# A change to a kernel

A Trainium2 kernel in raw Bass. Each change is traced through the code before it is run; then its result is given, and at the end why.

## The inputs

From the reference program:

~~~python
D_MODEL = 1024
BATCH = 1
SEQ = 256
DEPTH = 2
N_EVEN = (DEPTH + 1) // 2
N_ODD = DEPTH // 2
DN_ALPHA = (2.0 * DEPTH) ** 0.25
DN_BETA = (8.0 * DEPTH) ** -0.25
LN_EPS = 1e-5
NEG = -1e30
Q_BLOCK = 128
GM_WIDTH = D_MODEL // 2
GM_GROUPS = 4
GM_GROUP_DIM = GM_WIDTH // GM_GROUPS
GM_CHUNK = 128
MLA_HEADS = 8
MLA_NOPE = 64
MLA_ROPE = 32
MLA_V = 64
MLA_Q_RANK = D_MODEL // 4
MLA_KV_RANK = D_MODEL // 8
ROPE_BASE = 10000.0
AB_IN = 2 * GM_WIDTH + MLA_Q_RANK + MLA_KV_RANK + MLA_ROPE
AB_MIX = GM_WIDTH + MLA_HEADS * MLA_V
AB_SPLITS = (GM_WIDTH, 2 * GM_WIDTH, 2 * GM_WIDTH + MLA_Q_RANK,
             2 * GM_WIDTH + MLA_Q_RANK + MLA_KV_RANK)
NSA_HEADS = 16
NSA_GROUPS = 2
NSA_HPG = NSA_HEADS // NSA_GROUPS
NSA_DH = 64
NSA_CMP_LEN = 32
NSA_CMP_STRIDE = 16
NSA_CMP_HIDDEN = 256
NSA_SEL_LEN = 64
NSA_TOPK = 8
NSA_SEL_QBLOCK = 64
NSA_WINDOW = 512
NSA_BRANCHES = 3
NSA_KV = NSA_GROUPS * NSA_DH
C_MIX = NSA_HEADS * NSA_DH
NSA_FORCE = 1e4
MOE_GROUPS = 4
TOP_K = 2
def setup_inputs(seed=0):
    out = dict(first_inputs(seed))
    for name, value in second_inputs(seed + 1).items():
        if name != "x":
            out[name + "_2"] = value
    return out
def setup_inputs(seed=0):
    import zlib
    import numpy as np
    out = dict(_drawn_inputs(seed))
    spreads = {}
    factors = {'ab_gm_ln_b': 3.218,
     'ab_mla_q_norm': 4.335,
     'c_gate_b': 2.726,
     'mlstm_b_i_2': 45.608,
     'mlstm_norm_w_2': 3.019,
     'norm_xattn_w_2': 8.0,
     'norm_mem_w_2': 3.113,
     'norm_final_w_2': 8.411}
    for name, (base, spread) in spreads.items():
        noise = np.random.default_rng([zlib.crc32(name.encode()), seed]).standard_normal(out[name].shape)
        drawn = base * np.exp(spread * noise) if base else spread * noise
        out[name] = __import__('jax').numpy.asarray(drawn.astype(out[name].dtype))
    for name, factor in factors.items():
        out[name] = (out[name] * factor).astype(out[name].dtype)
    return out
~~~

## The kernel

This version passes the check below. Parts that the changes do not touch are left out, as marked.

~~~python
import math
from contextlib import ExitStack
import numpy as np
import concourse.bass as bass
from concourse import mybir
F32 = mybir.dt.float32
F32R = mybir.dt.float32r
I32 = mybir.dt.int32
U32 = mybir.dt.uint32
ALU = mybir.AluOpType
ACT = mybir.ActivationFunctionType
AX_X = mybir.AxisListType.X
P = 128
TOK = 256
TT = TOK // P
D = 1024
# ... lines 17 to 21 left out
DEPTH = 2
# ... lines 23 to 25 left out
class Signal:
    def __init__(self, sem):
        self.sem, self.count, self.base = sem, 0, 0
# ... lines 29 to 31 left out
    def at(self, n):
        assert n > 0
        return self.sem, self.base + n
    def now(self):
        return self.sem, self.count
# ... lines 37 to 87 left out
def idle_products(c, pe, n, bank):
    for _ in range(n):
        c.nc.tensor.matmul(c.psum[:, bank, 0:TOK], c.ident[:, :], c.mask[:, :], start=True, stop=True)
# ... lines 91 to 97 left out
class Core:
    def __init__(self, nc, ctx):
        self.nc, self.ctx = nc, ctx
        self.signals = {}
# ... lines 102 to 115 left out
    def new_sem(self, name):
        return self.ctx.enter_context(self.nc.semaphore(name))
    def sig(self, name):
        if name not in self.signals:
            self.signals[name] = Signal(self.new_sem(name))
        return self.signals[name]
    def link(self, eng, ins):
        name = {self.nc.vector: "dve", self.nc.scalar: "act", self.nc.gpsimd: "pool"}[eng]
        s = self.sig(f"{name}_step")
        ins.then_inc(*s.up())
        eng.wait_ge(*s.now())
    def dve(self, ins):
        self.link(self.nc.vector, ins)
    def act(self, ins):
# ... lines 130 to 135 stand in the diff
        total = (4 if pool else 3) * self.ended[pool]
        @self.block.tensor
        def _(pe):
            pe.drain().then_inc(*s.up())
            pe.wait_ge(s.sem, total)
        @self.block.scalar
        def _(act):
            act.drain().then_inc(*s.up())
            act.wait_ge(s.sem, total)
        @self.block.vector
        def _(dve):
            dve.drain().then_inc(*s.up())
            dve.wait_ge(s.sem, total)
        if pool:
            @self.block.gpsimd
            def _(pool):
                pool.drain().then_inc(*s.up())
                pool.wait_ge(s.sem, total)
        for x in self.signals.values():
            x.base = x.count
def constants(c):
# ... lines 157 to 160 left out
    c.S, c.S_rounded = c.sb_twice("scores", [P, 2, 8, TOK])
    c.PT, c.PT_rounded = c.sb_twice("probs_turned", [P, 2, 512])
    c.diag = c.PT[:, :, :].rearrange("p j (t n) -> p j t n", n=P)[:, :, 0:TT]
    c.scaled = c.S[:, :, :, :].rearrange("p a b t -> p (a b t)")[:, 0:TT * D].rearrange("p (t d) -> p t d", d=D)
# ... lines 165 to 169 left out
    c.gain, c.bias = c.sb("gain", [P, D]), c.sb("bias", [P, D])
# ... lines 171 to 180 left out
    def _(pool):
# ... lines 182 to 186 left out
        nc.gpsimd.affine_select(out=c.ident[:, :], in_=c.ident[:, :], compare_op=ALU.not_equal, fill=1.0,
                                base=0, pattern=[[-1, P]], channel_multiplier=1)
        nc.gpsimd.affine_select(out=c.tri01[:, :], in_=c.tri01[:, :], compare_op=ALU.is_ge, fill=0.0,
                                base=0, pattern=[[1, P]], channel_multiplier=-1)
        nc.gpsimd.affine_select(out=c.mask[:, :], in_=c.mask[:, :], compare_op=ALU.is_ge, fill=NEG,
                                base=P, pattern=[[-1, TOK]], channel_multiplier=1)
    primed = c.sig("first_word_ready")
    @c.block.vector
    def _(dve):
        nc.vector.memset(c.recip[:, 0:1], 0.0).then_inc(*primed.up())
    @c.block.scalar
    def _(act):
        act.dma_start(c.x[:, :, :], c.arg["x"][0].rearrange("(t p) d -> p t d", p=P)).then_inc(*x_landed.up(16))
        act.wait_ge(*primed.now())
        nc.scalar.activation(c.recip[:, 0:1], c.recip[:, 0:1], ACT.Copy)
        act.wait_ge(*x_landed.now())
# ... lines 203 to 206 left out
    def _(pool):
        for dst, src in items:
            pool.dma_start(dst, src, allow_slow_non_contiguous=True).then_inc(*landed.up(16))
# ... lines 210 to 212 left out
    def _(act):
        for dst, src in items:
            act.dma_start(dst, src, allow_slow_non_contiguous=True).then_inc(*landed.up(16))
        act.wait_ge(*landed.now())
def bcast(v, n=P):
    return v.partition_broadcast(n)
def transpose_stage(c, groups, join=True, before=None, first_bank=0, needs=None, name="blocks"):
    nc = c.nc
    turned, copied = c.sig(f"{name}_turned"), {"act": c.sig(f"{name}_copied_act"), "dve": c.sig(f"{name}_copied_dve"),
# ... lines 222 to 224 left out
    def _(pe):
        for g, (ins, dst, who) in enumerate(groups):
# ... lines 227 to 230 left out
            if g >= 8:
                w0 = groups[g - 8][2]
                pe.wait_ge(*copied[w0].at(sum(x[2] == w0 for x in groups[:g - 7])))
            for i, a in enumerate(ins):
                last = nc.tensor.transpose(c.psum[0:a.shape[1], (g + first_bank) % 8, i * P:(i + 1) * P], a, c.ident[:, :])
            last.then_inc(*turned.up())
    def copies(eng, name, copy):
        for g, (ins, dst, who) in enumerate(groups):
# ... lines 239 to 246 left out
            eng.wait_ge(*turned.at(g + 1))
            copy(dst, src).then_inc(*copied[name].up())
    @c.block.scalar
    def _(act):
        copies(act, "act", lambda d, s: nc.scalar.activation(d, s, ACT.Copy))
    @c.block.vector
    def _(dve):
        copies(dve, "dve", nc.vector.tensor_copy)
    if join:
        c.join()
def split_copy(c, name, eng, dst, src, ready, high, done):
# ... lines 258 to 261 left out
    else:
        done_now = done.up()
        eng.wait_ge(high.sem, high.base + done.count - done.base)
        c.nc.vector.tensor_tensor(lo, src, hi.bitcast(F32), ALU.subtract).then_inc(*done_now)
def rows_to_columns(c, src, dst, n, join=True):
# ... lines 267 to 276 left out
def norm_stage(c, items, join=True, done=None):
# ... lines 278 to 299 left out
    def _(act):
        for j, it in enumerate(items):
            n = it["src"].shape[1]
            act.wait_ge(*have_stats.at(j + 1))
            nc.scalar.activation(c.rstd[:, j, 0:n, :], c.var[:, j, 0:n, :], ACT.Sqrt).then_inc(*have_rstd.up())
# ... lines 305 to 318 left out
                    last = nc.vector.scalar_tensor_tensor(dst, dst, r, it["bias"], ALU.mult, ALU.add)
# ... lines 320 to 341 left out
    def _(act):
        if landed is not None:
            act.wait_ge(*landed)
        for t in range(TT):
            junk = c.psum[:, 4 * j + 2 * t:4 * j + 2 * t + 2, :].rearrange("p a b -> p (a b)")
            nc.scalar.activation(junk, src[:, t, :], ACT.Square, accum_out=c.stats[:, j, t, 0:1])
        act.drain().then_inc(*summed.up())
    @c.block.vector
    def _(dve):
        if landed is not None:
            dve.wait_ge(*landed)
        for t in range(TT):
            nc.vector.tensor_tensor(y[:, t, :], src[:, t, :], gain, ALU.mult)
        dve.wait_ge(*summed.now())
        nc.vector.tensor_scalar(var, ss, 1.0 / D, RMS_EPS, ALU.mult, ALU.add).then_inc(*rooted.up())
    @c.block.scalar
    def _(act):
        act.wait_ge(*rooted.now())
        nc.scalar.activation(r, var, ACT.Sqrt).then_inc(*rooted.up())
    @c.block.vector
    def _(dve):
        dve.wait_ge(*rooted.now())
        inverse_root(c, r, var, c.newton[:, 0:TT, :])
        for t in range(TT):
            nc.vector.tensor_scalar(c.diag[:, j, t, :], c.ident[:, :], c.rstd[:, j, t, :], None, ALU.mult)
        dve.drain().then_inc(*ready.up())
def rms_columns(c, parts, join=True):
    nc = c.nc
    turned, high, done = c.sig("rms_turned"), c.sig("rms_high"), c.sig("rms_split")
# ... lines 371 to 373 left out
    def _(pe):
        for g, (j, y, dst, k0, t) in enumerate(groups):
            pe.wait_ge(*c.sig(f"rms_diagonal_{j}").now())
            for i in range(4):
                last = nc.tensor.matmul(c.psum[:, bank(g), i * P:(i + 1) * P], y[:, t, (k0 + i) * P:(k0 + i + 1) * P],
                                        c.diag[:, j, t, :], start=True, stop=True)
            last.then_inc(*turned.up())
    def copies(eng, which, copy):
# ... lines 382 to 390 left out
    def _(act):
        copies(act, 0, lambda d, s: nc.scalar.activation(d, s, ACT.Copy))
    @c.block.vector
    def _(dve):
        copies(dve, 1, nc.vector.tensor_copy)
    if join:
        c.join()
def rms_steps(c, src, gain, y, landed, ready, junk):
# ... lines 399 to 406 left out
    def scale(dve):
# ... lines 408 to 423 left out
def half_norm_steps(c, h, gain, landed, ready):
# ... lines 425 to 437 left out
    def scale(dve):
# ... lines 439 to 456 left out
def column_steps(c, j, y, dst, banks, first):
    nc = c.nc
    turned, high, done = c.sig("rms_turned"), c.sig("rms_high"), c.sig("rms_split")
# ... lines 460 to 514 left out
class RowsByHalves(Rows):
    def multiply(self, c, pe, pair):
        columns = c.sig("rms_split")
# ... lines 518 to 563 left out
class Step:
    def __init__(self, who, run):
        self.who, self.run = who, run
def split(eng, name, tiles):
    for tile in tiles:
        if tile.s is not None and name not in tile.split_by:
# ... lines 570 to 578 left out
    def _(act):
        split(act, "act", tiles)
    @c.block.vector
    def _(dve):
        split(dve, "dve", tiles)
def projection(c, jobs, join=True, then=None):
    taken = {"act": c.sig("results_taken_act"), "dve": c.sig("results_taken_dve")}
# ... lines 586 to 600 left out
    def takes(eng, name):
        for job in order:
# ... lines 603 to 609 left out
            if job.who == name:
                eng.wait_ge(*job.ready)
                job.take(job.out(c, j % 4)).then_inc(*taken[name].up())
    @c.block.scalar
    def _(act):
        takes(act, "act")
    @c.block.vector
    def _(dve):
        takes(dve, "dve")
# ... lines 619 to 622 left out
def attention(c, batches, n, dv, q, k, v, out, scale, bias, paired=True, causal=True, gated=None, join=True, ahead=(), weight=None, then=None, between={}, third=None, idle=0, begin=None):
# ... lines 624 to 628 left out
    S = c.S[:, :, :, :].rearrange("p a (h b) t -> p (a h) b t", h=2)
    neg_max, row_sum = (x[:, :, :].rearrange("p a (h b) -> p (a h) b", h=2) for x in (c.neg_max, c.row_sum))
    scored, scaled, maxed = c.sig("scores_ready"), c.sig("scores_scaled"), c.sig("maxima_ready")
    probs, turned, copied = c.sig("probs_ready"), c.sig("probs_turned"), c.sig("turned_probs_copied")
    pv_group, written = c.sig("pv_group_done"), c.sig("outputs_written")
    for x in (scored, scaled, maxed, probs, turned, copied, pv_group, written):
        x.base = x.count
# ... lines 636 to 638 left out
    units = [(j, h) for j in range(len(batches)) for h in range(quads)]
# ... lines 640 to 649 left out
    def _(pe):
        def scores(u):
            (j, h), nk = units[u], kts[units[u][0]] * P
            t, b = batches[j]
            if u >= 2:
                pe.wait_ge(*scaled.at(u - 1))
# ... lines 656 to 659 left out
        def turn(g):
            u, blocks = groups[g]
            pe.wait_ge(*probs.at(g + 1))
            if g >= 2:
                pe.wait_ge(*copied.at(g - 1))
# ... lines 665 to 667 left out
            last.then_inc(*turned.up())
        def pv(g):
# ... lines 670 to 672 left out
            pe.wait_ge(*copied.at(g + 1))
            if u >= 2:
                pe.wait_ge(*written.at(u - 1))
# ... lines 676 to 702 left out
    def _(act):
# ... lines 704 to 719 left out
        for u in range(len(units)):
            mine = of_unit[u]
            more = len(of_unit[u + 1]) if gated is None and u + 1 < len(units) else 0
            for x, g in enumerate(mine):
                act.wait_ge(*turned.at(g + 1))
                if g >= PTS:
                    act.wait_ge(*pv_group.at(g - PTS + 1))
                nc.scalar.activation(PT[g % PTS], c.psum[:, 4 + g % 2, :], ACT.Copy).then_inc(*copied.up())
                for part in range(x * more // len(mine), (x + 1) * more // len(mine)):
                    exps(u + 1, part)
            if u == len(units) // 2 - 1:
                split(act, "act", ahead[1:])
    @c.block.vector
    def _(dve):
        def finish(u):
            j, h = units[u]
# ... lines 736 to 741 left out
            if u >= 2:
                dve.wait_ge(*written.at(u - 1))
# ... lines 744 to 749 left out
            if paired:
# ... lines 751 to 756 left out
            nc.vector.tensor_tensor(dst, o, rr, ALU.mult).then_inc(*written.up())
            if then is not None:
                then(dve, t, b, h, written)
        def prepare(u):
            (j, h) = units[u]
            (t, b), nk = batches[j], kts[j] * P
            dve.wait_ge(*scored.at(u + 1))
            if u >= 4:
                dve.wait_ge(*turned.at(last_group[u - 4]))
            sc = c.psum[:, 2 * (u % 2):2 * (u % 2) + 2, :].rearrange("p a (b k) -> p (a b) k", b=2)[:, :, 0:nk]
            dst = S[:, u % 4, :, 0:nk]
            if gated is not None and nk == TOK:
                for i in range(4):
                    last = nc.vector.tensor_tensor_reduce(dst[:, i, :], sc[:, i, :], gated[0](t, nk)[:, i, :], scale, 0.0,
                                                          ALU.mult, ALU.add, row_sum[:, u % 4, i:i + 1])
                dve.drain().then_inc(*scaled.up())
                dve.wait_ge(*scaled.now())
                dve.drain().then_inc(*probs.up(len(of_unit[u])))
            elif gated is not None:
                nc.vector.scalar_tensor_tensor(dst, sc, scale, gated[0](t, nk), ALU.mult, ALU.mult).then_inc(*scaled.up())
                dve.wait_ge(*scaled.now())
                nc.vector.tensor_reduce(row_sum[:, u % 4, :], dst, AX_X, ALU.add).then_inc(*probs.up(len(of_unit[u])))
            elif signs[u] < 0:
                for i in range(4):
                    nc.vector.tensor_tensor_reduce(dst[:, i, :], sc[:, i, :], bias(t, h, nk)[:, i, :], -scale, 3e38,
                                                   ALU.add, ALU.min, neg_max[:, u % 4, i:i + 1])
                dve.drain().then_inc(*scaled.up())
                maxed.up()
                dve.drain().then_inc(maxed.sem, 1)
            else:
                if bias is None:
                    nc.vector.tensor_scalar(dst, sc, scale, None, ALU.mult).then_inc(*scaled.up())
                else:
                    nc.vector.scalar_tensor_tensor(dst, sc, scale, bias(t, h, nk), ALU.mult, ALU.add).then_inc(*scaled.up())
                dve.wait_ge(*scaled.now())
                nc.vector.tensor_reduce(neg_max[:, u % 4, :], dst, AX_X, ALU.max, negate=True).then_inc(*maxed.up())
        for x in range(len(units) + 3):
            if x < len(units):
# ... lines 795 to 801 stand in the diff
    if join:
        c.join()
GM_W, GM_G = 512, 4
MLA_H, MLA_NOPE, MLA_ROPE, MLA_V = 8, 64, 32, 64
MLA_QK = MLA_NOPE + MLA_ROPE
MLA_QR, MLA_KVR = 256, 128
ROPE_BASE = 10000.0
def causal_bias(c):
    def bias(t, h, nk):
        m = c.mask[:, TOK - nk:TOK]
        return m.unsqueeze(1).broadcast_to([P, 4, nk])
    return bias
# ... lines 814 to 818 left out
def post_norm(c, columns=True):
    done = c.sig("rows_normed")
    landed = c.sig("norm_params_landed").now()
    @c.block.vector
    def _(dve):
        dve.wait_ge(*landed)
    norm_stage(c, [dict(src=c.x[:, :, :], dst=c.x[:, :, :], kind="ln", eps=LN_EPS, gain=c.gain[:, :],
                        bias=c.bias[:, :])], join=False, done=done)
    if columns:
# ... lines 828 to 834 stand in the diff
        for t in range(TT):
            c.nc.vector.bn_stats(c.bn[:, t, h, :], c.x[:, t, h * 512:(h + 1) * 512])
    return run
ROUTER_DVE = (6, 7)
def norm_in_columns(c, halves_seen=1, rows_later=False):
# ... lines 840 to 845 left out
    normed_act, normed_dve, turned = c.sig("router_rows_normed_act"), c.sig("router_rows_normed_dve"), c.sig("router_rows_turned")
    columns_act, columns_dve, done = c.sig("router_columns_act"), c.sig("router_columns_dve"), c.sig("rows_normed")
    halves = [slice(0, 512), slice(512, D)]
    @c.block.tensor
    def _(pe):
        idle_products(c, pe, 10 if halves_seen else 15, 4)
        for g in range(KD // 2):
            pe.wait_ge(*normed_act.at(g // 2 + 1))
            pe.wait_ge(*normed_dve.at(g // 2 + 1))
            for j in range(2):
                for t in range(TT):
                    k = 2 * g + j
                    last = nc.tensor.transpose(c.psum[:, 4 + g, (2 * j + t) * P:(2 * j + t + 1) * P],
                                               c.scaled[:, t, k * P:(k + 1) * P], c.ident[:, :])
            last.then_inc(*turned.up())
# ... lines 861 to 863 left out
    def _(act):
# ... lines 865 to 867 left out
        for cols in halves:
            nc.scalar.activation(c.scaled[:, 0, cols], c.x[:, 0, cols], ACT.Identity, bias=shift[:, 0, :], scale=rstd[:, 0, :]).then_inc(*normed_act.up())
        act.wait_ge(*landed)
        for k in range(KD):
            if k not in ROUTER_DVE:
                act.wait_ge(*turned.at(k // 2 + 1))
                nc.scalar.activation(c.xT[:, k, :], column(k), ACT.Identity, bias=c.bias_columns[:, k:k + 1],
                                     scale=c.gain_columns[:, k:k + 1]).then_inc(*columns_act.up())
    def both_rows(dve):
        for t in range(TT):
            nc.vector.scalar_tensor_tensor(c.x[:, t, :], centred[:, t, :], rstd[:, t, :], c.bias[:, :], ALU.mult, ALU.add).then_inc(*done.up())
    @c.block.vector
    def _(dve):
# ... lines 881 to 894 left out
        for cols in halves:
            nc.vector.tensor_scalar(c.scaled[:, 1, cols], c.x[:, 1, cols], rstd[:, 1, :], shift[:, 1, :], ALU.mult, ALU.add).then_inc(*normed_dve.up())
        centre(0)
        centre(1)
        for k in ROUTER_DVE:
            dve.wait_ge(*turned.at(k // 2 + 1))
# ... lines 901 to 922 left out
def ab_mixer(c, cat, ctx, ahead):
# ... lines 924 to 964 left out
    def _(dve):
        for i in range(half):
            f = float(np.exp(np.float32(-math.log(ROPE_BASE)) * np.float32(i) / np.float32(half), dtype=np.float32))
            nc.vector.memset(freq[:, i:i + 1], f)
        nc.vector.memset(vrow[:, :, MLA_H * MLA_V:], 0.0)
        dve.drain()
# ... lines 971 to 1092 left out
    projection(c, jobs, join=False)
# ... lines 1094 to 1098 left out
    attention(c, [(t, 0) for t in range(TT)], MLA_H, MLA_V, ahead=ahead(),
# ... lines 1100 to 1102 left out
              scale=MLA_QK ** -0.5, bias=causal_bias(c), paired=False)
NSA_H, NSA_G, NSA_D = 16, 2, 64
NSA_HPG = NSA_H // NSA_G
CMP_LEN, CMP_STRIDE, CMP_HID = 32, 16, 256
NCMP = TOK // CMP_STRIDE - CMP_LEN // CMP_STRIDE + 1
# ... lines 1108 to 1110 left out
def nsa_mixer(c, cat, ctx, ahead):
# ... lines 1112 to 1141 left out
    def _(pool):
# ... lines 1143 to 1150 left out
        c.pool(nc.gpsimd.affine_select(out=own_block[:, :], in_=own_block[:, :], compare_op=ALU.is_ge, fill=0.0,
                                       base=0, pattern=[[-NCMP, NSA_HPG]], channel_multiplier=1))
        nc.gpsimd.affine_select(out=own_block[:, :], in_=own_block[:, :], compare_op=ALU.is_ge, fill=0.0,
                                base=NCMP - 1, pattern=[[NCMP, NSA_HPG]], channel_multiplier=-1)
# ... lines 1155 to 1162 left out
    at = lambda i: C_MIX + i * NSA_KV
# ... lines 1164 to 1196 left out
    queries = [Cols(parts, w_in, j * 256, 256, "dve" if j % 2 else "act",
                    (dve_copy if j % 2 else act_copy)(qT[:, 2 * j:2 * j + 2, :])) for j in range(4)]
# ... lines 1199 to 1237 left out
    def _(act):
        act.wait_ge(c.ring.used, c.cmp_tile)
        nc.scalar.activation(hid[:, :, :], c.psum[:, 0:2, 0:NSA_G * NCMP], ACT.Gelu_apprx_tanh)
        for m in range(2):
            nc.scalar.activation(hid_stack[:, m].rearrange("p g (h n) -> p g h n", n=NCMP),
                                 c.psum[:, 2 + m, 0:NSA_G * NCMP].rearrange("p (g n) -> p g n", g=NSA_G).unsqueeze(2).broadcast_to(
                                     [P, NSA_G, NSA_HPG, NCMP]), ACT.Gelu_apprx_tanh)
        act.drain().then_inc(*squashed.up())
        act.wait_ge(*built.at(3))
        nc.scalar.activation(gates[:, :, :], gates[:, :, :], ACT.Sigmoid)
    scored, softened, keyed = c.sig("cmp_scores"), c.sig("cmp_probs"), c.sig("cmp_keys")
    exped, in_exp = c.sig("cmp_exp"), c.sig("cmp_centred")
    turned, copied, out_ready, valued = c.sig("cmp_turned"), c.sig("cmp_copied"), c.sig("cmp_out"), c.sig("cmp_values")
# ... lines 1251 to 1265 left out
    def _(pe):
        pe.wait_ge(*keyed.at(1))
        for t in range(TT):
            for p in range(NSA_H // 2):
                last = nc.tensor.matmul(c.psum[:, t, 2 * p * NCMP:2 * p * NCMP + P], qT[:, p, t * P:(t + 1) * P],
                                        kc[:, 2 * p // NSA_HPG, :], start=True, stop=True)
            last.then_inc(*scored.up())
# ... lines 1273 to 1291 left out
    def _(act):
        act.wait_ge(*in_exp.at(1))
        nc.scalar.activation(sc[:, :, :, :], sc[:, :, :, :], ACT.Exp).then_inc(*exped.up())
# ... lines 1295 to 1311 left out
    def _(act):
        for t in range(TT):
            act.wait_ge(*out_ready.at(2 * t + 1))
            nc.scalar.activation(oc[:, t, 0:512], c.psum[:, 2 * t, :], ACT.Copy).then_inc(*taken_act.up())
    @c.block.vector
    def _(dve):
        for t in range(TT):
            dve.wait_ge(*turned.at(t + 1))
            nc.vector.tensor_copy(pcT[:, t].rearrange("p g q -> p (g q)"), c.psum[0:stack, 4 + t, 0:TOK]).then_inc(*copied.up())
        for t in range(TT):
            dve.wait_ge(*out_ready.at(2 * t + 2))
            nc.vector.tensor_copy(oc[:, t, 512:], c.psum[:, 2 * t + 1, :]).then_inc(*taken_dve.up())
# ... lines 1324 to 1327 left out
        at = (branch + 1) * 16 + g * 8 + 4 * h
# ... lines 1329 to 1331 left out
        at = slice(g * 512 + h * 256, g * 512 + (h + 1) * 256)
# ... lines 1333 to 1358 left out
    gate_squashed, hidden_ready, added = c.sig("gate_squashed"), c.sig("hidden_ready"), c.sig("chunk_added")
    columns = c.sig("rms_split")
# ... lines 1361 to 1506 left out
    def _(dve):
        dve.wait_ge(*c.sig("router_params_landed").now())
        dve.wait_ge(*ready.at(1))
        if again is not None:
            m = again.shape[2]
            nc.vector.tensor_tensor(again, c.psum[:, 0:TT, 0:m], br[:, 0:m].unsqueeze(1).broadcast_to([P, TT, m]), ALU.add)
        c.dve(nc.vector.tensor_tensor(logits, c.psum[:, 0:TT, 0:n], br.unsqueeze(1).broadcast_to([P, TT, n]), ALU.add))
# ... lines 1514 to 1528 left out
        self.window_low, self.turned = c.sig("window_low_ready"), c.sig("hidden_turned")
# ... lines 1530 to 1533 left out
        self.base = {x: x.count for x in self.halves + (self.window_low, self.windowed, self.rows_act, self.rows_dve, self.rows_turned)}
# ... lines 1535 to 1608 left out
        before = q - HIGHS if q >= HIGHS else q - HIGHS + 3 * self.chunks - self.per
# ... lines 1610 to 1751 left out
SLOTS = 2 * TOK
# ... lines 1753 to 1771 left out
        self.gate_made, self.rows_taken, self.turned = c.sig("small_gate_made"), c.sig("small_rows_taken"), c.sig("small_turned")
        self.squash_done, self.hidden_ready, self.written = c.sig("small_squashed"), c.sig("small_hidden"), c.sig("small_written")
# ... lines 1774 to 1776 left out
        self.base = {x: x.count for x in self.each}
# ... lines 1778 to 1790 left out
    def by_width(self, eng, x, i, small, wide, count=None):
# ... lines 1792 to 2004 left out
    def _(act):
        if ready is not None:
            act.wait_ge(*ready)
        nc.scalar.activation(high, rows, ACT.Copy).then_inc(*rounded.up())
# ... lines 2009 to 2012 left out
def sparse_experts(c, n, chunks, unroll, narrow, rows, oh, pw, gate, up, down, outT, alpha, ctx, params=(), meanwhile=None, rows_low=None, join=True):
# ... lines 2014 to 2044 left out
    def _(pool):
        c.pool(nc.gpsimd.iota(iota_i, pattern=[[1, SLOTS]], base=0, channel_multiplier=0))
        nc.gpsimd.tensor_copy(iota, iota_i).then_inc(*iotas.up())
        nc.gpsimd.memset(xg[:, :, SLOTS:], 0.0)
        if params:
            pool.wait_ge(*c.sig("rows_normed").now())
            pool.wait_ge(*c.sig("router_columns_act").now())
# ... lines 2052 to 2115 left out
    hidden_ready, written = c.sig("hidden_ready"), c.sig("expert_written")
# ... lines 2117 to 2141 left out
    def landed(pe, tile, i):
        q = tile % RING
        sem, count = full(tile)
# ... lines 2145 to 2149 left out
    def by_width(eng, x, i, body):
        e = x + unroll * i
        count = eng.value_load(cnt_i[0:1, bass.ds(e, 1)], min_val=0, max_val=TOK)
# ... lines 2153 to 2167 left out
    def _(act):
        act.wait_ge(*spread_turned.now())
        nc.scalar.activation(spread[:, 0:2, :].rearrange("p s t -> p (s t)"), c.psum[:, 6, :], ACT.Copy).then_inc(spread_act.sem, 1)
        first_high(act, 0)
        for k in (1, 3, 4, 5, 7):
            act.wait_ge(*gathered.at(k + 1))
            nc.scalar.activation(xg[:, k, 0:SLOTS], c.psum[:, k, :], ACT.Copy)
            if k == 1:
                first_high(act, 1)
    @c.block.vector
    def _(dve):
        dve.wait_ge(*spread_turned.now())
        nc.vector.tensor_copy(spread[:, 2:4, :].rearrange("p s t -> p (s t)"), c.psum[:, 7, :]).then_inc(spread_dve.sem, 1)
        for k in (0, 2, 6):
            dve.wait_ge(*gathered.at(k + 1))
            nc.vector.tensor_copy(xg[:, k, 0:SLOTS], c.psum[:, k, :])
            if k < 6:
                first_low(dve, k // 2)
    c.join()
    @c.block.tensor
    def _(pe):
        pe.wait_ge(*weighed.now())
        for s in range(SLOTS // P):
            ss = slice(s * P, (s + 1) * P)
            for t in range(TT):
                last = nc.tensor.matmul(c.psum[:, 7, s:s + 1], GW[:, t, ss], c.ones[:, 0:1], start=(t == 0), stop=(t == TT - 1))
        last.then_inc(*slots_summed.up())
# ... lines 2195 to 2199 left out
        def _(pe):
            small.tensor(pe)
        @c.block.scalar
        def _(act):
            small.scalar(act)
        @c.block.vector
        def _(dve):
            small.vector(dve, take_slot_weights)
    def split_streams():
        wide_x = xw[:, 0, :, :]
        @c.block.tensor
        def _(pe):
            for e in range(n):
                by_width(pe, 0, e, lambda w: way.tensor(pe, e, lambda: pe.wait_ge(*nth(written, e, 0, 0)), spare) if w == narrow
                         else way.wide_tensor(pe, e, wide_x, spare))
        @c.block.scalar
        def _(act):
            o = offset(act, 0, 0)
            way.window_high(act, 0, o)
            for e in range(n):
                here, o = o, offset(act, 0, e + 1) if e + 1 < n else None
                following = None if o is None else (lambda: way.window_high(act, e + 1, o))
                by_width(act, 0, e, lambda w: way.scalar(act, e, gate_squashed, following) if w == narrow
                         else way.wide_scalar(act, e, here, wide_x, written, hidden_ready, gate_squashed, following, spare))
        @c.block.vector
        def _(dve):
            nc.vector.memset(outT[:, 0, 0:1], 0.0).then_inc(written.sem, 1)
# ... lines 2227 to 2247 left out
    rows_low = xg_rounded[:, :, :].rearrange("p k s -> p (k s)")[:, 0:SLOTS // P * D].rearrange("p (s h d) -> p s h d", h=2, d=512)
    mixed, slots_turned = c.sig("experts_mixed"), c.sig("slots_turned")
# ... lines 2250 to 2253 left out
    def _(pe):
# ... lines 2255 to 2262 left out
        def mix(s):
            for t in range(TT):
# ... lines 2265 to 2270 left out
                if s == SLOTS // P - 1:
                    last.then_inc(*mixed.up())
# ... lines 2273 to 2279 left out
    def _(act):
        for g in range(2 * (SLOTS // P)):
            s, h = g // 2, g % 2
            act.wait_ge(*slots_turned.at(g + 1))
            nc.scalar.activation(rows_high[:, s, h, :], c.psum[:, 4 + g % 4, :], ACT.Copy, scale=slot_w[:, s:s + 1]).then_inc(*slots_high.up())
    @c.block.vector
    def _(dve):
# ... lines 2287 to 2291 left out
        for t in range(TT):
            dve.wait_ge(*mixed.at(t + 1))
            nc.vector.scalar_tensor_tensor(c.x[:, t, :], c.x[:, t, :], alpha, c.psum[:, 2 * t:2 * t + 2, :].rearrange("p h n -> p (h n)"),
                                           ALU.mult, ALU.add).then_inc(*c.sig("chunk_added").up())
# ... lines 2296 to 2307 left out
    def _(pool):
        c.nc.gpsimd.memset(wr[:, :, n:], 0.0).then_inc(*c.sig("router_padded").up())
    return wr, br
def route_hier(c, layer, params, ctx):
# ... lines 2312 to 2327 left out
    def _(pool):
        nc.gpsimd.iota(iota_i[:, :], pattern=[[1, 8]], base=0, channel_multiplier=0).then_inc(*iotas.up())
    @c.block.vector
    def _(dve):
        nc.vector.memset(g8[:, :, :], -3e38)
        dve.wait_ge(*iotas.now())
        nc.vector.tensor_copy(iota[:, :], iota_i[:, :])
        dve.drain()
    parts, rows_low = split_rows(c, c.x[:, :, :], c.sig("rows_normed").at(2))
# ... lines 2337 to 2370 left out
    def _(act):
        act.wait_ge(*c.sig("router_centred").at(1))
        nc.scalar.activation(eg[:, :, :], eg[:, :, :], ACT.Exp)
        nc.scalar.activation(behind[:, :, :], behind[:, :, :], ACT.Exp)
        act.drain().then_inc(*exped.up())
# ... lines 2376 to 2386 left out
    return oh, (pw, weigh, weights), parts, rows_low
def hier_moe(c, layer, router, meanwhile):
    nc, arg = c.nc, c.arg
    router_params, ctx = router
    with ctx:
        oh, pw, parts, rows_low = route_hier(c, layer, router_params, ctx)
        one = lambda v: (lambda e, j: v[bass.ds(e, 1)].rearrange("a p k f -> (a p) k f"))
        sparse_experts(c, MOE_G * MOE_E, 1, 6, 128, parts, oh, pw,
                       one(arg["moe_w_gate"][layer].rearrange("e (p k) f -> e p k f", p=P)),
                       one(arg["moe_w_up"][layer].rearrange("e (p k) f -> e p k f", p=P)),
                       one(arg["moe_w_down"][layer].rearrange("e (p k) f -> e p k f", p=P)),
                       None, DN_ALPHA, ctx,
# ... lines 2399 to 2405 stand in the diff
Z_V, Z_O, Z_IF, Z_GLU = 2 * ML_W, 3 * ML_W, 4 * ML_W, 4 * ML_W + 2 * ML_H
Z_FQ = Z_GLU + 2 * CF_W
Z_FF = Z_FQ + 3 * FX_W
def pre_norm(c, gain, idle):
    junk = c.S[:, 1, :, :].rearrange("p k t -> p (k t)").rearrange("p (t d) -> p t d", t=TT)
    nc, blocks = c.nc, {"pe": c.block.tensor, "act": c.block.scalar, "dve": c.block.vector}
    @c.block.scalar
    def _(act):
        nc.scalar.activation(c.var[:, 3, 0, :], c.ones[:, 0:1], ACT.Sqrt)
    @c.block.tensor
    def _(pe):
        idle_products(c, pe, idle, 0)
    for step in rms_steps(c, c.x, gain, c.scaled, c.sig("gain_landed").now(), lambda: c.sig("gain_landed").now(), junk) + \
            column_steps(c, 0, c.scaled, c.xs, (4, 5, 6, 7), 0):
# ... lines 2420 to 2436 left out
    flat, at = c.S[:, :, :, :].rearrange("p a b t -> p (a b t)"), 0
# ... lines 2438 to 2466 left out
def hybrid_mixer(c, layer, cat, buffers, claims, ahead):
# ... lines 2468 to 2476 left out
    scaled_copy = lambda dst: (lambda r: nc.scalar.activation(dst, r, ACT.Copy, scale=FX_D ** -0.5))
# ... lines 2478 to 2494 left out
    def gate_logs(act):
        act.wait_ge(*abs_ready.at(1))
        c.act(nc.scalar.activation(ab[:, :, :], ab[:, :, :], ACT.Exp, scale=-1.0))
        nc.scalar.activation(ab[:, :, :], ab[:, :, :], ACT.Ln, bias=c.ones[:, 0:1]).then_inc(*log_ready.up())
# ... lines 2499 to 2510 left out
    def decay_rows(h0):
        def fill(pe, banks):
            if h0 == 0:
                pe.wait_ge(*c.sig("results_taken_dve").at(3))
# ... lines 2515 to 2540 left out
    def convolve(dve, taps, n, x, acc, wt, b):
        for k in taps:
            for i in range(n):
                if k:
                    dve.wait_ge(step.sem, step.count - n + 1)
# ... lines 2546 to 2595 left out
    def _(pool):
        pool.wait_ge(*c.sig("rms_turned").now())
# ... lines 2598 to 2600 left out
    def _(pool):
        nc.gpsimd.memset(qk_in[:, :, 0:pad], 0.0)
        nc.gpsimd.memset(cf_in[:, :, 0:cpad], 0.0)
        nc.gpsimd.memset(fv[:, :, FX_W:], 0.0)
        pool.drain().then_inc(*padded.up())
    projection(c, jobs, join=False)
    edges, copies = c.sig("results_taken_dve").now(), c.sig("results_taken_act").now()
    def results(pe):
        pe.wait_ge(*edges)
        pe.wait_ge(*copies)
        pe.wait_ge(*padded.now())
    half = lambda i: slice((i % 2) * 64, (i % 2) * 64 + 64)
    third = c.xT[:, 0:2, :].rearrange("p k t -> p (k t)")
    attention(c, [(t, 0) for t in range(TT)], FX_H, FX_D,
# ... lines 2615 to 2617 left out
              scale=1.0, bias=lambda t, h, nk: decay(df, FX_H, t)[:, 4 * h:4 * h + 4],
# ... lines 2619 to 2622 left out
    def _(act):
        act.wait_ge(*edges)
        nc.scalar.activation(og, og, ACT.Sigmoid).then_inc(*c.sig("heads_gated").up())
    attention(c, [(t, 0) for t in range(TT)], ML_H, ML_D,
# ... lines 2627 to 2629 left out
              scale=ML_D ** -0.5, bias=None, between={1: glu[9].run}, third=third, join=False,
              gated=(lambda t, nk: decay(dm, ML_H, t), lambda t: floor[:, t, :]))
    hybrid_tail(c, cat, cf, vo, norm_w, ln_w, ln_b, step.now(), fox_written)
def hybrid_tail(c, cat, cf, vo, norm_w, ln_w, ln_b, conv_done, fox_written):
# ... lines 2634 to 2640 left out
    turned, squared, summed, rooted = c.sig("conv_turned"), c.sig("heads_squared"), c.sig("variances_ready"), c.sig("variance_roots")
    normed, made, mixed = c.sig("conv_normed"), c.sig("conv_squashed"), c.sig("heads_mixed")
    columns, high, low = c.sig("columns_turned"), c.sig("columns_high"), c.sig("columns_low")
    order = (4, 6, 2, 0)
    ready = {4: None, 6: None, 2: made, 0: mixed}
    scaled, copied, written = (c.sig(x).now() for x in ("scores_scaled", "turned_probs_copied", "outputs_written"))
    @c.block.tensor
    def _(pe):
        pe.wait_ge(*conv_done)
        pe.wait_ge(*scaled)
        for t in range(TT):
            for i in range(2):
                last = nc.tensor.transpose(c.psum[:, t, i * P:(i + 1) * P], cf[:, i, t * P:(t + 1) * P], c.ident[:, :])
            last.then_inc(*turned.up())
        pe.wait_ge(*copied)
        pe.wait_ge(*fox_written)
        for x, k in enumerate(order):
            if ready[k] is not None:
                if k == 2:
                    idle_products(c, pe, 20, 2)
                    pe.wait_ge(*written)
# ... lines 2662 to 2666 left out
            last.then_inc(*columns.up())
# ... lines 2668 to 2670 left out
    def _(act):
        def take(x):
            act.wait_ge(*columns.at(x + 1))
            nc.scalar.activation(c.xh[:, order[x]:order[x] + 2, :], result(x), ACT.Copy).then_inc(*high.up())
        take(0)
        act.wait_ge(*written)
# ... lines 2677 to 2680 left out
        act.wait_ge(*normed.at(1))
# ... lines 2682 to 2685 left out
    def _(dve):
# ... lines 2687 to 2690 left out
        for t in range(TT):
            dve.wait_ge(*turned.at(t + 1))
# ... lines 2693 to 2710 left out
        dve.drain().then_inc(*normed.up())
# ... lines 2712 to 2714 left out
        nc.vector.tensor_tensor(cat[:, :, 0:ML_W], hm, og, ALU.mult).then_inc(*mixed.up())
# ... lines 2716 to 2718 left out
XA_H, XA_D = 4, 128
XA_W = XA_H * XA_D
def cross_attention(c, layer, before, after):
    nc, arg = c.nc, c.arg
    with ExitStack() as ctx:
# ... lines 2724 to 2726 left out
        qT, kT, v = sb("qT", [P, XA_H, TOK]), sb("kT", [P, XA_H, TOK]), sb("v", [P, TT, XA_W])
        o, oT = sb("o", [P, TT, XA_W]), tuple(x[:, 0:XA_H, :] for x in c.xs)
# ... lines 2729 to 2731 left out
        queries = [Cols(c.xs, wq, 0, 256, "act", cp(qT[:, 0:2, :])), Cols(c.xs, wq, 256, 256, "dve", dcp(qT[:, 2:4, :]))]
        keys = [Cols(memT, wkv, 0, 256, "act", cp(kT[:, 0:2, :])), Cols(memT, wkv, 256, 256, "dve", dcp(kT[:, 2:4, :]))]
        values = [Rows(memT, wkv, 512, 512, "act", cp(v[:, :, :]))]
        columns = c.sig("rms_split")
        load_ahead(c, "mem_landed", [(mem[:, :, :], arg["mem_2"][0].rearrange("(t p) d -> p t d", p=P))])
        rms_scales(c, 1, mem, c.gain[:, :], rows, c.sig("mem_landed").now())
        junk = c.S[:, 1, :, :].rearrange("p k t -> p (k t)").rearrange("p (t d) -> p t d", t=TT)
# ... lines 2739 to 2745 stand in the diff
        jobs = residual_jobs(c, oT, arg["xattn_w_o_2"][layer], 1.0)
        attention(c, [(t, 0) for t in range(TT)], XA_H, XA_D, ahead=claim(c, jobs),
# ... lines 2748 to 2755 stand in the diff
        projection(c, jobs[:1] + steps[0] + jobs[1:] + [Step("pe", lambda pe: idle_products(c, pe, 14, 4))] + steps[1] + columns,
                   join=False, then=after)
F2 = 2816
FFC = F2 // CH
EXP2 = 8
# ... lines 2761 to 2770 left out
def flat_moe(c, layer):
    nc, arg = c.nc, c.arg
    with ExitStack() as ctx:
# ... lines 2774 to 2783 left out
        rms_columns(c, [(0, c.scaled, c.xT)], join=False)
        @c.block.vector
        def _(dve):
            for t in range(TT):
                nc.vector.tensor_scalar(rows[:, t, :], c.scaled[:, t, :], c.rstd[:, 0, t, :], None, ALU.mult)
        @c.block.gpsimd
        def _(pool):
            nc.gpsimd.memset(zero[:, :], 0.0)
            nc.gpsimd.memset(wr[:, :, EXP2:], 0.0).then_inc(*c.sig("router_padded").up())
            nc.gpsimd.iota(iota_i[:, :], pattern=[[1, 8]], base=0, channel_multiplier=0)
        c.join()
        @c.block.vector
        def _(dve):
            nc.vector.tensor_copy(iota[:, :], iota_i[:, :])
            dve.drain()
        parts, rows_low = split_rows(c, rows)
        @c.block.vector
        def _(dve):
            rows_low(dve)
# ... lines 2803 to 2825 left out
        def _(act):
            act.wait_ge(*c.sig("router_centred").at(1))
            nc.scalar.activation(e1[:, :, :], e1[:, :, :], ACT.Exp).then_inc(*exped.up())
# ... lines 2829 to 2894 left out
def final_norm(c, out_rows):
    nc, res = c.nc, c.scaled
    var, r = c.var[:, 0, 0:TT, :], c.rstd[:, 0, 0:TT, :]
    added, landed = c.sig("chunk_added"), c.sig("gain_landed").now()
    summed, rooted, ready = c.sig("squares_summed_0"), c.sig("rms_root_0"), c.sig("rms_diagonal_0")
    gained, scaled, stored = c.sig("rows_normed"), c.sig("result_scaled"), c.sig("result_stored")
    @c.block.vector
    def _(dve):
        dve.wait_ge(*landed)
        dve.drain()
        nc.vector.tensor_tensor(res[:, 0, :], c.x[:, 0, :], c.gain[:, :], ALU.mult).then_inc(*gained.up())
        dve.wait_ge(*summed.at(TT))
        nc.vector.tensor_scalar(var, c.stats[:, 0, 0:TT, 0:1], 1.0 / D, RMS_EPS, ALU.mult, ALU.add).then_inc(*rooted.up())
    @c.block.scalar
    def _(act):
        nc.scalar.activation(c.var[:, 3, 0, :], c.ones[:, 0:1], ACT.Sqrt)
        for t in range(TT):
            act.wait_ge(*added.at(t + 1))
            junk = c.psum[:, 4 + 2 * t:6 + 2 * t, :].rearrange("p a b -> p (a b)")
            nc.scalar.activation(junk, c.x[:, t, :], ACT.Square, accum_out=c.stats[:, 0, t, 0:1])
            act.drain().then_inc(*summed.up())
        act.wait_ge(*rooted.at(1))
        nc.scalar.activation(r, var, ACT.Sqrt).then_inc(*rooted.up())
    @c.block.vector
    def _(dve):
        dve.wait_ge(*rooted.at(2))
        inverse_root(c, r, var, c.newton[:, 0:TT, :])
        dve.drain().then_inc(*ready.up())
        nc.vector.scalar_tensor_tensor(res[:, 1, :], c.x[:, 1, :], c.rstd[:, 0, 1, :], c.gain[:, :], ALU.mult, ALU.mult).then_inc(*scaled.up())
    @c.block.scalar
    def _(act):
        act.wait_ge(*ready.at(1))
        act.wait_ge(*gained.at(1))
        c.act(nc.scalar.activation(res[:, 0, :], res[:, 0, :], ACT.Copy, scale=c.rstd[:, 0, 0, :]))
        act.dma_start(out_rows[:, 0, :], res[:, 0, :]).then_inc(*stored.up(16))
        act.wait_ge(*scaled.at(1))
        act.dma_start(out_rows[:, 1, :], res[:, 1, :]).then_inc(*stored.up(16))
        act.wait_ge(*stored.now())
def build(nc, arg, out):
    with ExitStack() as ctx:
# ... lines 2935 to 2937 left out
        c.block = ctx.enter_context(nc.Block(no_gpsimd_drain=True))
        constants(c)
        rows_to_columns(c, c.x, c.xs, KD, join=False)
        def stages():
            for layer, mixer in enumerate((ab_mixer, nsa_mixer)):
                with ExitStack() as m:
# ... lines 2944 to 2946 left out
                    load_ahead(c, "norm_params_landed", [(c.gain[:, :], bcast(arg["ln1_g"][layer])),
                                                         (c.bias[:, :], bcast(arg["ln1_b"][layer])),
                                                         (c.gain_columns[:, :], arg["ln1_g"][layer].rearrange("(k p) -> p k", p=P)),
                                                         (c.bias_columns[:, :], arg["ln1_b"][layer].rearrange("(k p) -> p k", p=P))])
                    rows_to_columns(c, cat, c.xs, KD, join=False)
# ... lines 2952 to 2954 left out
                    def _(pool):
                        pool.wait_ge(*joined)
                router_ctx = ExitStack()
                router = hier_buffers(c, layer, router_ctx), router_ctx
                jobs.insert(1, Step("dve", half_stats(c, 0)))
# ... lines 2960 to 2966 left out
                hier_moe(c, layer, router, claim_hybrid if layer == DEPTH - 1 else None)
                if layer < DEPTH - 1:
                    c.late_rows = norm_in_columns(c, halves_seen=0, rows_later=True)
                    c.join()
            for layer in range(DEPTH):
                with ExitStack() as m:
                    cat = c.sb(f"cat{2 + layer}", [P, TT, D], ctx=m)
# ... lines 2974 to 2984 stand in the diff
                    hybrid_mixer(c, layer, cat, hybrid_params, claims, lambda: claim(c, jobs))
                dense = []
                def claim_dense():
                    start, tiles = claim_dense_ffn(c)
                    dense.append(start)
                    return tiles
# ... lines 2991 to 2999 left out
def kernel(**inputs):
# ... lines 3001 to 3014 left out
    return r.results[0]["out_0_dram"]
~~~

## The check

Each version is built for the chip and then run in the instruction-level simulator with its race detector on. The run must end, and the outputs must be finite and agree with the reference within bounds. A version can fail by a data race, a semaphore race, a deadlock, NaN or inf, wrong values, a read of memory that it has not written, or a refusal by the build. The simulator fills memory that was never written with NaN and refuses most reads of bytes that still belong to an earlier tile.

## Change 1, to the kernel above

~~~diff
--- before.py
+++ after.py
@@ -130,6 +130,9 @@
         self.link(self.nc.scalar, ins)
     def pool(self, ins):
         self.link(self.nc.gpsimd, ins)
+    def count_from_here(self):
+        for x in self.signals.values():
+            x.base = x.count
     def join(self, pool=True):
         s = self.sig("stage_ended" if pool else "stage_ended_without_pool")
         self.ended[pool] += 1
@@ -795,7 +798,7 @@
                 prepare(x)
             if x >= 3:
                 finish(x - 3)
-            if x == len(units):
+            if x == (len(units) if len(units) <= 4 else len(units) * 3 // 4):
                 split(dve, "dve", ahead)
             if x in between:
                 between[x](dve)
@@ -828,7 +831,8 @@
         transpose_stage(c, [([c.x[:, t, (k + i) * P:(k + i + 1) * P] for i in range(4)], c.xT[:, k:k + 4, t * P:(t + 1) * P],
                              "dve" if k else "act") for t in range(TT) for k in (0, 4)],
                         join=False, before=lambda g: done.at(g // 2 + 1))
-    c.join()
+    if columns:
+        c.join()
 def half_stats(c, h):
     def run(dve):
         dve.drain()
@@ -2399,7 +2403,7 @@
                        [(c.gain[:, :], bcast(arg["ln2_g"][layer])), (c.bias[:, :], bcast(arg["ln2_b"][layer]))] + ([
                            (c.gain_columns[:, :], arg["ln2_g"][layer].rearrange("(k p) -> p k", p=P)),
                            (c.bias_columns[:, :], arg["ln2_b"][layer].rearrange("(k p) -> p k", p=P))] if layer < DEPTH - 1 else []),
-                       meanwhile, rows_low, join=layer == DEPTH - 1)
+                       meanwhile, rows_low, join=False)
 ML_H, ML_D, FX_H, FX_D = 4, 64, 8, 64
 ML_W, CF_W, FX_W = ML_H * ML_D, D // 4, FX_H * FX_D
 ML_K, CF_K = 4, 31
@@ -2739,7 +2743,17 @@
         projection(c, before[:1] + column_steps(c, 1, rows, memT, (4, 5, 6, 7), 0) + before[1:] + rms_steps(
             c, c.x, c.bias[:, :], c.scaled, c.sig("gain_landed").now(), lambda: c.sig("results_taken_dve").at(2), junk) + [
             Step("pe", lambda pe: pe.wait_ge(*columns.at(TT * 2)))] + keys + column_steps(c, 0, c.scaled, c.xs, (5, 7, 2, 3), TT * 2) + values + [
-            Step("pe", lambda pe: pe.wait_ge(*columns.at(TT * 4)))] + queries)
+            Step("pe", lambda pe: pe.wait_ge(*columns.at(TT * 4)))] + queries, join=False)
+        edges, copies = c.sig("results_taken_dve").now(), c.sig("results_taken_act").now()
+        def results(pe):
+            pe.wait_ge(*edges)
+            pe.wait_ge(*copies)
+        added = c.sig("rms_split").now()
+        @c.block.gpsimd
+        def _(pool):
+            pool.wait_ge(*added)
+            pool.wait_ge(*edges)
+        c.count_from_here()
         load_ahead(c, "gain_landed", [
             (c.bias[:, :], bcast(arg["norm_ffn_w_2"][layer])),
             (c.gain[:, :], bcast(arg["norm_mix_w_2"][layer + 1] if layer < DEPTH - 1 else arg["norm_final_w_2"]))])
@@ -2748,8 +2762,21 @@
                   q=lambda t, b, i: qT[:, i, t * P:(t + 1) * P], k=lambda b, i, nk: kT[:, i, 0:nk],
                   v=lambda b, i, s: v[:, s, i * XA_D:(i + 1) * XA_D],
                   out=lambda t, b: o[:, t, :].rearrange("p (h d) -> p h d", h=XA_H),
-                  scale=XA_D ** -0.5, bias=None, paired=False, causal=False)
-        rows_to_columns(c, o, oT, XA_H)
+                  scale=XA_D ** -0.5, bias=None, paired=False, causal=False, begin=results, join=False)
+        written, copied, scaled = (c.sig(x).now() for x in ("outputs_written", "turned_probs_copied", "scores_scaled"))
+        @c.block.tensor
+        def _(pe):
+            pe.wait_ge(*scaled)
+            pe.wait_ge(*copied)
+            pe.wait_ge(*written)
+        rows_to_columns(c, o, oT, XA_H, join=False)
+        turned = c.sig("turned_split").now()
+        @c.block.tensor
+        def _(pe):
+            pe.wait_ge(*turned)
+        @c.block.gpsimd
+        def _(pool):
+            pool.wait_ge(*turned)
         landed, taken = c.sig("gain_landed").now(), c.sig("results_taken_dve")
         steps = [half_norm_steps(c, h, c.bias[:, :], landed, lambda h=h: taken.at(h + 1)) for h in range(2)]
         columns = column_steps(c, 0, c.scaled, c.xs, (4, 5, 6, 7), 0) if after else []
@@ -2974,11 +3001,31 @@
                     gain = c.gain[:, :]
                     if layer == 0:
                         gain = cat[:, 0, :]
+                        mixed, taken = c.sig("chunk_added").now(), c.sig("slot_rows_low").now()
+                        @c.block.gpsimd
+                        def _(pool):
+                            pool.wait_ge(*mixed)
+                        c.count_from_here()
                         load_ahead(c, "gain_landed", [(gain, bcast(arg["norm_mix_w_2"][0]))])
                         @c.block.tensor
                         def _(pe):
-                            idle_products(c, pe, 18, 4)
+                            pe.wait_ge(*taken)
+                            idle_products(c, pe, 24, 4)
+                        @c.block.vector
+                        def _(dve):
+                            dve.wait_ge(*mixed)
                         post_norm(c, columns=False)
+                        normed = c.sig("rows_normed").now()
+                        @c.block.scalar
+                        def _(act):
+                            act.wait_ge(*normed)
+                        @c.block.tensor
+                        def _(pe):
+                            pe.wait_ge(*mixed)
+                        @c.block.gpsimd
+                        def _(pool):
+                            pool.wait_ge(*normed)
+                        c.count_from_here()
                     hybrid_params = hybrid_buffers(c, layer, m)
                     pre_norm(c, gain, (10, 16)[layer])
                     jobs = residual_jobs(c, c.xs, arg["w_out_2"][layer], 1.0)
~~~

### Trace

1. Hunks in order.
 - `count_from_here`: sets `x.base = x.count` for every signal; no instruction is issued.
 - `attention`: DVE's `split(dve, "dve", ahead)` moves from `x == len(units)` to three quarters of the units when there are more than 4.
 - `post_norm`: `c.join()` only when `columns`.
 - `hier_moe`: `join=False` for layer 1 also.
 - `cross_attention`: first projection, attention and `rows_to_columns` lose their joins; waits on `results_taken_*`, `rms_split`, `scores_scaled`, `turned_probs_copied`, `outputs_written`, `turned_split` appear on PE or Pool.
 - `stages`, layer 0 of the second half: waits on `chunk_added`, `slot_rows_low`, `rows_normed`; 24 idle products in bank 4; two base resets.

2. `count_from_here`. `at(n)` returns `self.base + n`, and `now()` returns the absolute count. Semaphores only climb, so a reset of the base at build time renumbers later `at` calls and changes no earlier wait. `join` ended with the same loop, so where `count_from_here` takes its place what is really removed is the drain and the four-engine meeting. Each removed meeting needs its edges replaced.

3. Moved split. MLA has 2 batches of 2 quads, so 4 units; fox has 4; cross-attention has 2. All keep `x == len(units)`. NSA has 16 heads. If it has 8 units, the split stands at x = 6, after `prepare(6)` and `finish(3)`. Could DVE wait on an ACT high split that itself needs DVE? ACT issues `split(act, "act", ahead[1:])` after unit `8 // 2 - 1 = 3`. Before it, ACT needs the turns of unit 3 and the exps of unit 4, hence the maxima from `prepare(4)`. DVE has issued that two trips earlier, and `finish(3)` already follows the PV of unit 3. With 16 units the split is at x = 12, after `finish(9)`, and ACT's is after unit 7. No cycle arises from the printed lines; the split of `ahead[0]` on ACT is in left-out lines.

4. First projection of `cross_attention` without its join. PE gets `begin=results`, waiting on `edges` and `copies`, which are all DVE and ACT takes. Those takes read in bank pairs `j % 4`, and the scores write banks 0 to 3, so the bank reuse is ordered, and qT, kT and v have been written before PE reads them. Banks 4 to 7: PE already passed `columns.at(TT * 4)` before the queries, so the column copies out of 5 and 7 are done.

5. Aliases there. `c.scaled` is the first 2048 elements of `c.S`, plane 0. DVE writes S in `prepare(0)` only after `scored.at(1)`, which PE reaches after consuming the scaled rows. `c.diag` lies in `c.PT`; ACT writes PT after `turned.at(1)`, also behind PE. MATMULs complete in program order on PE according to the Trainium skill's tensor page, so those reads are finished.

6. The load into `c.bias` and `c.gain`. Do earlier readers finish first? The readers are DVE's scaling in `rms_scales` and `rms_steps`. Pool waits on `rms_split` and on `edges`, both later than the diagonals that DVE makes after those reads. Closed.

7. Attention to `rows_to_columns`. PE waits on all of `scaled` (DVE's reads of banks 0 to 3), `copied` (ACT's reads of 4 and 5) and `written` (DVE's reads of PV results, and `o` complete). The transposes thus meet no live PSUM reader and no unwritten `o`. The target `oT` is `c.xs`, last read by the query products, which finished before `edges`. That orders the overwrite.

8. `rows_to_columns` to the last projection. PE and Pool wait on `turned_split`. A low split follows its high one, since `split_copy` waits on `high`, so the full count covers both readers of the turned banks. The lines that hand this name to `split_copy` as `done` are left out, so the count rests on them. Bases: `taken.at(h + 1)` counts from the reset after the first projection, and attention adds nothing to `results_taken_dve`, so `at(1)` is the first take of the residual. `column_steps(..., 0)` likewise counts `rms_split` from that reset, since neither attention nor the turning uses it.

9. End of `hier_moe` for layer 1. Buffers of the router and experts are released while engines may still run. `cat[:, 0, :]` is filled by a Pool load after `pool.wait_ge(*mixed)`. The two `chunk_added` increments come from DVE's sums over the last PE mixes; those needed `rows_high` and the lows from ACT and DVE. All compute readers of the old buffers are therefore behind `mixed`.

10. PSUM at that point. The slot rows were read from banks 4 to 7; PE waits on `slot_rows_low` before the products into bank 4. The mixes sat in banks 0 to 3, read by DVE's sum; PE waits on `mixed` before `pre_norm` puts products in bank 0. Both closed, the first by a left-out increment.

11. `c.x` through the norm. DVE waits on `mixed`, its own increment, before `norm_stage` reads c.x; the engine page says a same-engine read after write needs such a wait. ACT waits on `normed` before squaring c.x, and Pool waits before the hybrid loads. `have_stats.at(1)` has a fresh base.

12. Does DVE wait for its own norm before `rms_steps` reads c.x? The diff gives no DVE wait on `normed`, and `ready` here is only `gain_landed`. Whether `scale(dve)` or the end of `norm_stage` holds a drain is in left-out lines (319 to 341, 399 to 423); `final_norm`, of the same shape, prints `dve.wait_ge(*landed)` then `dve.drain()`. This stays the open point, neither shown as a fault nor closed by a printed line.

13. Weighing. No cycle, wrong count or PSUM overlap was found. The riskiest new access is DVE's read of c.x after the unjoined `post_norm`; its closing line would be a drain in the left-out body. On PE the riskiest is the transposing of `o`, closed by `pe.wait_ge(*written)`. The replaced edges are otherwise complete, so a pass is forecast, with a data race as the likeliest alternative.

Verdict before the run: it passes the check (chance of passing: 70 in 100).

### Result

The version passed the check.

## Why change 1 passed

A near version failed with a data race:

~~~text
RaceCondition: Single-core race (core 0)
READ(x) without proper synchronization with prior op WRITE(x) which is DVE instruction #882, but this READ is only synchronized with DVE instructions through #881.
Prior Instruction I-16612 : DVE TensorScalarPtr wait:S[experts_mixed]>=3 out=[dt.float32@x_set:[[2048, 128], [1, 1024]]] in=[dt.float32@x_set:[[2048, 128], [1, 1024]], 1.4142135623730951, dt.float32@psum_set:[[4096, 128], [1, 1024]]] op0=AluOpType.mult reverse0=False op1=AluOpType.add reverse1=False apply_transpose=False is_tensor_scalar_addr=False is_scalar_tensor_tensor=True is_tensor_tensor_scan=False negate_second_output=False  update:S[chunk_added]++1
[cut]
~~~

From that version to this one:

~~~diff
--- before.py
+++ after.py
@@ -3012,4 +3012,7 @@
                             pe.wait_ge(*taken)
                             idle_products(c, pe, 24, 4)
+                        @c.block.vector
+                        def _(dve):
+                            dve.wait_ge(*mixed)
                         post_norm(c, columns=False)
                         normed = c.sig("rows_normed").now()
~~~

The riskiest place is the end of the last `hier_moe`, whose call of `sparse_experts` now passes `join=False`. The removed join carried `dve.drain()` and a meeting of engines. DVE's final sums write `c.x` with `.then_inc(*c.sig("chunk_added").up())`, and `post_norm` next has DVE read `c.x` in `norm_stage`.

The wait already inside `post_norm` does not cover this: its `landed` is `norm_params_landed`, not the `gain_landed` load that Pool issues after `mixed`. Queue order does not cover it either. The Trainium skill's Vector engine page says the pipeline flush between operations is not a data-visibility fence and does not make a same-engine read after write safe; a semaphore wait does. The message applies the same rule.

The line that keeps it right is `dve.wait_ge(*mixed)` before `post_norm(c, columns=False)`, where `mixed` is `c.sig("chunk_added").now()`. The near version differs only by that block. Its message names the prior write as DVE #882, which multiplies `x` by the scalar 1.414, equal to `DN_ALPHA`, and increments `chunk_added` by 1, and says the read is synchronized only through #881. The reader is not printed; it is likely the norm's first DVE read of `c.x`, since a DVE wait cures it. Pool and PE have their own waits on `mixed`, and ACT's first squaring waits on `normed`. What the chip does without the wait was not run.

The trace in hindsight. Step 11 decided it: "DVE waits on `mixed`, its own increment, before `norm_stage` reads c.x" is the line whose absence raced in the near version. Step 13 ranked a later access, the read of c.x after the norm, as riskiest; the run shows the earlier read was the one the added wait protects.

Step 12 is false in one detail: "lines 319 to 341" are not all left out. The marker says 320 to 341, and the line before it, the `scalar_tensor_tensor` with `it["bias"]`, is printed. Likewise line 407, `def scale(dve):`, is printed inside its "399 to 423". Its open doubt is settled for the simulator: no race was reported there.

Steps 3, 8, 10 and 12 rested on left-out lines. The pass also settles the doubts in steps 8 and 10 for the simulator.

To carry over. When a join between two stages is removed, check that an engine which wrote a buffer waits on its own completion count, or on a signal issued behind a wait on that count, or drains, before it reads that buffer, and that any wait or drain already there follows that write.
